# A change to a kernel

A Trainium2 kernel in Tile. Each change is traced through the code before it is run; then its result is given, and at the end why.

## The inputs

From the reference program:

~~~python
D_MODEL = 2048
BATCH = 1
SEQ = 128
DEPTH = 2
DEC_BATCH = 1
DEC_SEQ = 512
PAST_LEN = 128
GRID_W = 64
WIN_R = 8
WIN_C = 16
Q_BLOCK = 128
EPS = 1e-6
ROPE_BASE = 10000.0
N_EVEN = (DEPTH + 1) // 2
N_ODD = DEPTH // 2
NA_DIM = 128
NA_WIDTH = D_MODEL // 2
NA_HEADS = NA_WIDTH // NA_DIM
MLA_NOPE = 128
MLA_ROPE = 64
MLA_V = 128
MLA_WIDTH = D_MODEL // 2
MLA_HEADS = MLA_WIDTH // MLA_V
MLA_Q_LORA = D_MODEL // 4
MLA_KV_LORA = D_MODEL // 8
EVEN_SPLITS = (NA_WIDTH, NA_WIDTH, NA_WIDTH, NA_WIDTH, MLA_Q_LORA, MLA_KV_LORA, MLA_ROPE, MLA_WIDTH)
EVEN_IN = 4 * NA_WIDTH + MLA_Q_LORA + MLA_KV_LORA + MLA_ROPE + MLA_WIDTH
DIFF_HEADS = 8
DIFF_D = D_MODEL // (2 * DIFF_HEADS)
DIFF_WIDTH = 2 * DIFF_HEADS * DIFF_D
ODD_IN = 4 * DIFF_WIDTH
NA_SCALE = NA_DIM ** -0.5
MLA_SCALE = (MLA_NOPE + MLA_ROPE) ** -0.5
DIFF_SCALE = DIFF_D ** -0.5
kernel_name = 'hybrid_diffusion_na_mla_diffattn_step'
~~~

The reference program's inputs, by name, type and shape:

~~~text
x_prompt: float32 [1, 128, 2048]
x_sample: float32 [1, 512, 2048]
cache_na_k: float32 [1, 1, 128, 8, 128]
cache_na_v: float32 [1, 1, 128, 8, 128]
cache_mla_ckv: float32 [1, 1, 128, 256]
cache_mla_kpe: float32 [1, 1, 128, 64]
cache_diff_k: float32 [1, 1, 128, 8, 256]
cache_diff_v: float32 [1, 1, 128, 8, 256]
c: float32 [1, 2048]
c_ctx: float32 [2048]
w_ada: float32 [2, 2048, 6144]
b_ada: float32 [2, 6144]
g_pre: float32 [2, 2048]
g_post: float32 [2, 2048]
w_in_even: float32 [1, 2048, 5952]
w_out_even: float32 [1, 2048, 2048]
na_rpb: float32 [1, 8, 15, 31]
mla_g_q: float32 [1, 512]
mla_w_uq: float32 [1, 512, 1536]
mla_g_kv: float32 [1, 256]
mla_w_ukv: float32 [1, 256, 2048]
w_in_odd: float32 [1, 2048, 8192]
w_out_odd: float32 [1, 2048, 2048]
diff_lambda: float32 [1, 4, 128]
diff_g: float32 [1, 256]
~~~

## The kernel

This version passes the check below. Parts that the changes do not touch are left out, as marked.

~~~python
import math
from contextlib import ExitStack
import concourse.bass as bass
from concourse import mybir
from concourse._compat import with_exitstack
from concourse.masks import make_identity
F32 = mybir.dt.float32
F32R = mybir.dt.float32r
AF = mybir.ActivationFunctionType
ALU = mybir.AluOpType
AX = mybir.AxisListType
D = 2048
NL = 512
NP = 128
NT = NL + NP
NA, NB = 384, 256
NH = NT // 2
GROUPS = ((0, NH), (NH, NH))
HL, HP = NL // 2, NP // 2
KT = D // 128
EPS = 1e-6
GRID_W = 64
ROWS = NL // GRID_W
NA_HEADS = 8
# ... lines 25 to 35 stand in the diff
NA_KE0 = [16, 0, 0, 0]
NA_MASK0 = [0, 256, 256, 640]
NA_RANGE = [(0, 256), (0, 384), (128, 512), (256, 512)]
@with_exitstack
def model(ctx, tc, i, o):
    nc = tc.nc
    cp = ctx.enter_context(tc.tile_pool(name="const", bufs=1))
    dp = ctx.enter_context(tc.tile_pool(name="dram", bufs=1, space=bass.MemoryType.DRAM))
    def pool(name, **kw):
        return tc.tile_pool(name=name, bufs=1, reuse_waits="tile", **kw)
    def space(stack, name, psum=False):
        return stack.enter_context(pool(name, **({"space": bass.MemoryType.PSUM} if psum else {})))
    banks_, keep, even, odd_ = ExitStack(), ExitStack(), ExitStack(), ExitStack()
    pp = space(banks_, "ps0", True)
    wp, ap = space(keep, "w0"), space(even, "act0")
    start_ = ExitStack()
    ap1, mp_ = space(start_, "act1"), space(start_, "mod0")
    xp = None
    mm = nc.tensor.matmul
    sub = ALU.subtract
    twice = ["pj"]
    def bank(tag):
        return pp.tile([128, 1024 if tag in ("sc", "tr") else 512], F32, tag=tag, bufs=2 if tag in twice else 1, name=tag)
    def cycle(*tags):
        while True:
            for tag in tags:
                t = bank(tag)
                yield t[:, :512]
                if tag in ("sc", "tr"):
                    yield t[:, 512:]
    def half2(t):
        return t.rearrange("p (h n) -> p h n", h=2)
    def hi_lo(src, hi, lo):
        nc.scalar.copy(out=hi, in_=src)
        nc.vector.tensor_tensor(out=lo, in0=src, in1=hi.bitcast(F32), op=sub)
    def load_raw(src, n=1024, parts=1):
# ... lines 72 to 76 left out
    def w_split(src=None, n=1024, raw=None):
# ... lines 78 to 108 left out
    u_dram = [[dp.tile([2, 128, NT], F32, name=f"u{l}_dram{k}") for k in range(KT // 2)] for l in range(2)]
    x1_dram = dp.tile([5, 128, D], F32, name="x1_dram")
    g_dram = [dp.tile([32, 128], F32, name=f"g_dram{l}") for l in range(2)]
    qm_dram = [dp.tile([128, NT], F32, name=f"qm_dram{b}") for b in range(12)]
    cf_dram = [dp.tile([128, NT], F32, name=f"cf_dram{b}") for b in range(7)]
    h_dram = [dp.tile([KT, 128, 2, NH], F32, name=f"h_dram{l}") for l in range(2)]
    pj_dram = [{k: [dp.tile([128, NT], F32, name=f"pj{l}_{k}{b}") for b in range((8, 16)[l])] for k in ("kqvgm", "kqvg")[l]}
# ... lines 116 to 118 left out
    def flat_act():
        return [ap.tile([128, KT * NA], F32R, tag=f"act0{x}", name=f"act0{x}") for x in "hl"]
# ... lines 121 to 126 left out
    def rstd_small(pool, ss, n, width, tag, bufs=2):
# ... lines 128 to 131 left out
        nc.vector.tensor_scalar(out=v, in0=ss, scalar1=1.0 / width, scalar2=EPS, op0=ALU.mult, op1=ALU.add)
        nc.gpsimd.tensor_tensor(out=y, in0=v, in1=nhalf[:, :n], op=ALU.pow)
        nc.vector.tensor_tensor(out=z, in0=y, in1=y, op=ALU.mult)
        nc.vector.tensor_tensor(out=z, in0=z, in1=v, op=ALU.mult)
        nc.vector.tensor_scalar(out=z, in0=z, scalar1=-0.5, scalar2=1.5, op0=ALU.mult, op1=ALU.add)
        nc.vector.tensor_tensor(out=y, in0=y, in1=z, op=ALU.mult)
        return y
    def transpose_to(ps, src, nblk):
        for b in range(nblk):
            nc.tensor.transpose(out=ps[:, b * 128:(b + 1) * 128], in_=src[:, b * 128:(b + 1) * 128], identity=ident)
    def ada(l, chunks, small="ada"):
        ps = bank("ada")
        for x, n in enumerate(chunks):
            for q in range(4):
                raw = mp_.tile([128, 1024], F32, tag="araw", bufs=ARAWB, name="araw")
                nc.sync.dma_start(out=raw, in_=i["wada"][l, n, q])
# ... lines 148 to 154 stand in the diff
        pt = bank(small)
        transpose_to(pt, ad, 4)
        s = mp_.tile([128, 4, 2], F32, tag="ads", bufs=2, name="ads")
        nc.vector.tensor_reduce(out=s, in_=pt[:, :512].rearrange("p (b j m) -> p b m j", b=4, j=4)[:, :, 0:2, :],
                                op=ALU.add, axis=AX.X)
        for x, n in enumerate(chunks):
            k0 = (n % 8) * 2
            dst = (shift, gscale, gate.rearrange("p m k -> p k m"))[n // 8][:, k0:k0 + 2, :]
            nc.vector.tensor_tensor(out=dst, in0=s[:, 2 * x:2 * x + 2], in1=bada[:, l, 2 * n:2 * n + 2, :], op=ALU.add)
            if n >= 16:
                nc.vector.tensor_tensor(out=dst, in0=dst, in1=gpost[:, l, k0:k0 + 2, :], op=ALU.mult)
            elif n >= 8:
                nc.vector.scalar_tensor_tensor(out=dst, in0=dst, scalar=1.0, in1=gpre[:, l, k0:k0 + 2, :],
                                               op0=ALU.add, op1=ALU.mult)
        if chunks[-1] == 23:
            pt = bank(small)
            nc.tensor.transpose(out=pt[:32, :128], in_=gate.rearrange("p m k -> p (m k)"), identity=ident)
            grow = mp_.tile([128, 512], F32, tag="ad", bufs=1, name="grow")[:32, :128]
            nc.scalar.copy(out=grow, in_=pt[:32, :128])
            nc.sync.dma_start(out=g_dram[l], in_=grow)
        yield
    def run(gen):
        for _ in gen:
            pass
    side = iter(())
    def side_step(n=1):
        for _ in range(n):
            next(side, None)
    def passes(hi, lo, ah, al):
        return ((hi, ah), (hi, al), (lo, ah))
    def nat_mms(outs, toks, wh, wl, first, last):
        for (out, opens), (ah, al) in zip(outs, toks):
            for n, (a, w) in enumerate(((ah, wh), (ah, wl), (al, wh))):
                mm(out, lhsT=a, rhs=w, start=(first and n == 0 and opens), stop=(last and n == 2),
                   skip_group_check=True)
    def softmax(pool, src, dst, z, shape3=False):
        m = pool.tile([128, 1], F32, tag="smm", bufs=4, name="smm")
        nc.vector.tensor_reduce(out=m, in_=src, op=ALU.max, axis=AX.XY if shape3 else AX.X, negate=True)
        nc.scalar.activation(out=dst, in_=src, func=AF.Exp, bias=m, accum_out=z)
    def rope(pool, xs, cos, sin, width, out):
        hw = width // 2
        for b in range(0, 128, width):
            for a, c in ((b, b + hw), (b + hw, b)):
                nc.vector.tensor_tensor(out=out[a:a + hw], in0=xs[c:c + hw], in1=sin[c:c + hw], op=ALU.mult)
        nc.vector.tensor_tensor(out=xs, in0=xs, in1=cos, op=ALU.mult)
        nc.vector.tensor_tensor(out=out, in0=out, in1=xs, op=ALU.add)
    act0, spare = first_half()
    act = [act0, [ap1.tile([128, KT, NH], F32R, tag=f"act1{x}", name=f"act1{x}") for x in "hl"]]
    first = ada(0, (0, 8), "po")
    with pool("x") as sp:
        trs = cycle("tr", "sc")
        xt = [sp.tile([128, D], F32, tag="x", bufs=5, name="x") for _ in range(5)]
# ... lines 207 to 210 left out
        for t, x in enumerate(xt):
# ... lines 212 to 217 left out
            nc.vector.tensor_tensor(out=ss, in0=ss2[:, 0:1], in1=ss2[:, 1:2], op=ALU.add)
            r = rstd_small(sp, ss, 1, D, "r")
            dg = mp_.tile([128, 128], F32, tag="dg", bufs=2, name="dg")
            nc.vector.tensor_scalar(out=dg, in0=ident, scalar1=r, scalar2=None, op0=ALU.mult)
            for kb in range(4):
                pt = next(trs)
                for b in range(4):
                    c = (kb * 4 + b) * 128
                    mm(pt[:, b * 128:(b + 1) * 128], lhsT=x[:, c:c + 128], rhs=dg, start=True, stop=True)
                ks = slice(kb * 4, (kb + 1) * 4)
                pt = pt.rearrange("p (k n) -> p k n", k=4)
                if t < 4:
                    hi_lo(pt, *[y[:, ks, (t % 2) * 128:(t % 2 + 1) * 128] for y in act[t // 2]])
# ... lines 231 to 239 stand in the diff
        accs = cycle("pj", "sc", "po", "pj")
        for p in range(8):
            if p == 0:
                run(first)
            ws = [w_split(i["wS"][p, :, 0:1024]), w_split(i["wS"][p, :, 1024:1792], 768)]
            ht = cfp.tile([128, 2, NT], F32, tag="ht", bufs=2, name="ht")
            for kk in range(2):
                k = 2 * p + kk
                for g, (n0, n) in enumerate(GROUPS):
                    for m, sl in ((0, slice(0, HL)), (1, slice(HL, NH))):
                        hk = ht[:, kk, n0 + sl.start:n0 + sl.stop]
                        nc.scalar.activation(out=hk, in_=act[g][0].bitcast(F32)[:, k, sl], func=AF.Identity,
                                             scale=gscale[:, k, m:m + 1], bias=shift[:, k, m:m + 1])
                        nc.vector.scalar_tensor_tensor(out=hk, in0=act[g][1].bitcast(F32)[:, k, sl],
                                                       scalar=gscale[:, k, m:m + 1], in1=hk, op0=ALU.mult, op1=ALU.add)
            ks = slice(2 * p, 2 * p + 2)
            for g, (n0, n) in enumerate(GROUPS):
                hi_lo(ht[:, :, n0:n0 + n], act[g][0][:, ks], act[g][1][:, ks])
            nc.sync.dma_start(out=h_dram[0][ks].rearrange("k p h n -> p k (h n)"), in_=ht)
            if p < 7:
                run(ada(0, (p + 1, 9 + p), "tr"))
            for b in range(7):
                hi, lo = ws[b // 4]
                for g, (n0, n) in enumerate(GROUPS):
                    ps = next(accs)
                    for kk in range(2):
                        c = ((b % 4) * 2 + kk) * 128
                        for x, (w, a) in enumerate(passes(hi, lo, *act[g])):
                            mm(ps[:, :n], lhsT=w[:, c:c + 128], rhs=a[:, 2 * p + kk],
                               start=(kk == 0 and x == 0), stop=(kk == 1 and x == 2))
                    dst = cf[b][:, n0:n0 + n]
                    if p == 0:
                        nc.scalar.copy(out=dst, in_=ps[:, :n])
                    else:
                        nc.vector.tensor_tensor(out=dst, in0=dst, in1=ps[:, :n], op=ALU.add)
# ... lines 275 to 300 left out
    def project_pairs(l, B0, spare, early):
        with pool(f"operands{l}") as sp:
# ... lines 303 to 308 left out
            src = h_dram[l].rearrange("k p h n -> p k h n")
# ... lines 310 to 339 left out
    def products(l, ops, spare, early):
        nonlocal pp
        groups, NE_ = PAIRS[l], NE[l]
        for _ in early:
# ... lines 344 to 347 left out
        with pool(f"str{l}") as sp:
# ... lines 349 to 389 left out
            def rope_steps(xs, kind, b):
# ... lines 391 to 394 left out
                ps = pj_dram[1][kind][b][:, NL:].rearrange("p (h n) -> p h n", h=2)
# ... lines 396 to 404 left out
                scale = DIFF_SCALE if kind == "q" else 1.0
# ... lines 406 to 421 left out
            def store1(kind, b, half, src, add):
                xs = xp.tile([128, NH], F32, tag="xs1", bufs=2, name="xs1")
                if half == 0:
                    nc.scalar.copy(out=xs, in_=src)
                    src = xs
# ... lines 427 to 433 left out
                ps = slice(half * HP, (half + 1) * HP)
# ... lines 435 to 442 left out
            for n in range(n_all):
# ... lines 444 to 447 left out
                r0, b0, r1, b1, _ = groups[g]
                if x == 0:
                    banks = [bank(t)[:, :NH] for t in ("b0", "b1", "pj")]
# ... lines 451 to 454 left out
                product(out, ws.pop(0), ops[PRODUCTS[x]], x in (0, 1, 3) or (is_early and x == 6))
                if x == (2 if is_early else 3):
                    xs = sp.tile([128, 2, NH], F32, tag="xs", name="xs")
                    nc.vector.tensor_tensor(out=xs[:, 0], in0=stash if is_early else out, in1=s_part[0], op=ALU.add)
                if x < 3:
                    nc.scalar.copy(out=s_part[x], in_=out)
                elif x == 4:
                    store1(r1, b1, 1, out, s_part[1])
                elif x == 5:
                    nc.vector.tensor_tensor(out=xs[:, 1], in0=out, in1=s_part[2], op=ALU.add)
                    new = (rope_steps if l else plain_steps)(xs, r0, b0)
                    next(new)
# ... lines 467 to 471 left out
                next(rope, None)
            for _ in rope:
                pass
    xp = space(even, "xs")
    project_pairs(0, act0, spare, early_products(0, act0))
    even.close()
    banks_.close()
    pp = space(banks_, "ps1", True)
    twice[:] = ["sc"]
    mctx = ExitStack()
    mp_ = space(mctx, "mod1")
# ... lines 483 to 494 stand in the diff
    nc.sync.dma_start(out=gkv, in_=i["gkv"])
    ckh = mp.tile([128, 2, 768], F32R, name="ckh")
    ckl = mp.tile([128, 2, 768], F32R, name="ckl")
    kps = mp.tile([128, NT], F32R, name="kps")
    kpf = mp.tile([128, 128], F32, name="kpf")
    nc.sync.dma_start(out=gsub, in_=i["diff_g"])
    nc.vector.tensor_scalar(out=gsub, in0=gsub, scalar1=(1.0 - LAM_INIT) * 0.5, scalar2=None, op0=ALU.mult)
    with pool("lam") as lp:
        lamb = lp.tile([128, 4, 128], F32, name="lamb")
        nc.sync.dma_start(out=lamb, in_=i["lam"].partition_broadcast(128))
        lam2 = lp.tile([128, 2], F32, name="lam2")
        for s in range(2):
            nc.vector.tensor_tensor(out=lamb[:, 2 * s], in0=lamb[:, 2 * s], in1=lamb[:, 2 * s + 1], op=ALU.mult)
            nc.vector.tensor_reduce(out=lam2[:, s:s + 1], in_=lamb[:, 2 * s], op=ALU.add, axis=AX.X)
        nc.scalar.activation(out=lam2, in_=lam2, func=AF.Exp)
        nc.vector.tensor_tensor(out=nlam, in0=lam2[:, 1:2], in1=lam2[:, 0:1], op=sub)
        nc.vector.tensor_scalar(out=nlam, in0=nlam, scalar1=-LAM_INIT, scalar2=None, op0=ALU.add)
    with pool("mla1") as m1:
        rtab = m1.tile([128, 2, NL], F32, name="rtab")
        nc.sync.dma_start(out=rtab, in_=i["rope_mla"])
        cqh = m1.tile([128, 4, NT], F32R, name="cqh")
        cql = m1.tile([128, 4, NT], F32R, name="cql")
        def latent_norm(fs, width, g, emit):
            pss = bank("po")
            acc = m1.tile([128, NT], F32, tag="acc", name="acc")
            nc.scalar.activation(out=acc, in_=fs[0], func=AF.Square)
            for f in fs[1:]:
                sq = m1.tile([128, NT], F32, tag="sq", bufs=1, name="sq")
                nc.scalar.activation(out=sq, in_=f, func=AF.Square)
                nc.vector.tensor_tensor(out=acc, in0=acc, in1=sq, op=ALU.add)
            for t in range(5):
                mm(pss[:, 8 * t:8 * t + 8], lhsT=acc[:, t * 128:(t + 1) * 128], rhs=ones[:, :8],
# ... lines 527 to 541 left out
        def emit_kv(b, f):
            nc.sync.dma_start(out=o["ckvT"][b], in_=f[:, NL:])
            hi_lo(f, ckh[:, b, 128:768], ckl[:, b, 128:768])
        latent_norm(cf[4:6], 256, gkv, emit_kv)
        raw = load_raw(i["ckv_ctxT"], 256).rearrange("p (x c) -> p x c", x=8)
        for b in range(2):
            hi_lo(raw[:, b], ckh[:, b, 0:128], ckl[:, b, 0:128])
        def stack_hi_lo(src, dst):
            nc.scalar.copy(out=dst, in_=src)
            nc.vector.tensor_tensor(out=dst[64:], in0=src[64:], in1=dst[64:].bitcast(F32), op=sub)
        xs = cf[6]
        nc.sync.dma_start(out=o["kpeT"], in_=xs[0:64, NL:])
        nc.vector.tensor_copy(out=kpf, in_=xs[:, NL:])
        rr = m1.tile([128, NT], F32, tag="sq", name="rr")[:, :NL]
        rope(m1, xs[:, :NL], rtab[:, 0], rtab[:, 1], 64, rr)
        stack_hi_lo(rr, kps[:, 128:NT])
        raw = load_raw(i["kpe_ctxT"], 128)
        stack_hi_lo(raw[:, :128], kps[:, 0:128])
        accs = cycle("sc", "po", "tr")
        for c in range(6):
            hi, lo = w_split(i["w_uq"][c])
            for b in range(2):
                blk = 2 * c + b
                xs = cfp.tile([128, NT], F32, tag=f"cf{blk % 4}", name="xs")
                for n0, n in ((0, 384), (384, 256)):
                    ps = next(accs)
                    for k in range(4):
                        w0 = (b * 4 + k) * 128
                        for x, (w, a) in enumerate(passes(hi, lo, cqh, cql)):
                            mm(ps[:, :n], lhsT=w[:, w0:w0 + 128], rhs=a[:, k, n0:n0 + n],
                               start=(k == 0 and x == 0), stop=(k == 3 and x == 2))
                    nc.scalar.activation(out=xs[:, n0:n0 + n], in_=ps[:, :n], func=AF.Copy, scale=MLA_SCALE)
                if blk >= 8:
                    rr = m1.tile([128, NT], F32, tag="sq", name="rr")[:, :NL]
                    rope(m1, xs[:, :NL], rtab[:, 0], rtab[:, 1], 64, rr)
                    nc.sync.dma_start(out=qm_dram[blk][:, :NL], in_=rr)
# ... lines 578 to 588 stand in the diff
        x = {}
        if e2 == 0:
            x["w"] = load_raw(i["w_ukv"][p])
            x["qpp"] = m2.tile([128, 128], F32, tag="qpp", bufs=2, name="qpp")
            nc.sync.dma_start(out=x["qpp"], in_=qm_dram[8 + p][:, NL:])
        x["q"] = load_raw(None)
        nc.sync.dma_start(out=x["q"][:, :NL], in_=qm_dram[hd][:, :NL])
        for h in range(2):
            nc.sync.dma_start(out=x["q"][64 * h:64 * h + 64, NL:], in_=qm_dram[8 + p][rows, :NL])
        x["qp"] = m2.tile([128, 128], F32, tag="qp", bufs=2, name="qp")
        nc.sync.dma_start(out=x["qp"], in_=qm_dram[hd][:, NL:])
# ... lines 600 to 644 stand in the diff
        vs = slice(e2 * 128, e2 * 128 + 128)
        if e2 == 0:
            P["w"] = hi, lo = w_split(raw=x["w"])
            P["qpp"] = x["qpp"]
            bg, sm = bank("sc"), bank("tr")
            outs = [(bg[:, t * 256:(t + 1) * 256], t % 2 == 0) for t in range(4)]
            outs += [(sm[:, :256], True), (sm[:, 256:512], False)]
            for b in range(2):
                toks = [(ckh[:, b, t * 128:(t + 1) * 128], ckl[:, b, t * 128:(t + 1) * 128]) for t in range(6)]
                c = slice(512 + b * 256, 768 + b * 256)
                nat_mms(outs, toks, hi[:, c], lo[:, c], b == 0, b == 1)
            P["v"] = vh, vl = [m2.tile([128, 5, 256], F32R, tag=f"v{n}", name=f"v{n}") for n in "hl"]
            P["vp"] = m2.tile([128, 256], F32, tag="vp", name="vp")
            hi_lo(bg.rearrange("p (t c) -> p t c", t=4), vh[:, 0:4], vl[:, 0:4])
            hi_lo(sm[:, :256], vh[:, 4], vl[:, 4])
            nc.scalar.copy(out=P["vp"], in_=sm[:, 256:512])
        (hi, lo), (vh, vl), vp, qpp = P["w"], P["v"], P["vp"], P["qpp"]
        rows = slice(64 * e2, 64 * e2 + 64)
        qh, ql, qph, qpl = [m2.tile([128, NL], F32R, tag=n, name=n) for n in ("qh", "ql", "qph", "qpl")]
        hi_lo(x["q"][:, :NL], qh, ql)
        hi_lo(x["q"][:, NL:], qph, qpl)
        kh, kl = [m2.tile([128, 768], F32R, tag=n, name=n) for n in ("kh", "kl")]
        kf = m2.tile([128, 128], F32, tag="kf", name="kf")
        ps = half2(bank("sc"))
        for h in range(2):
            for b in range(2):
                w0 = (e2 * 2 + b) * 128
                for n, (w, a) in enumerate(passes(hi[:, w0:w0 + 128], lo[:, w0:w0 + 128], ckh, ckl)):
                    mm(ps[:, h, :384], lhsT=w, rhs=a[:, b, h * 384:(h + 1) * 384], start=(b == 0 and n == 0),
                       stop=(b == 1 and n == 2))
        hi_lo(ps[:, :, :384], half2(kh), half2(kl))
        nc.scalar.copy(out=kf, in_=ps[:, 1, 256:384])
        H = {}
        def unit(t):
            s = {}
            qs = slice(t * 128, (t + 1) * 128)
            def scores():
                ps = half2(bank("sc"))
                seq = [(qh[:, qs], kh), (qh[:, qs], kl), (ql[:, qs], kh), (qph[:, qs], kps), (qpl[:, qs], kps)]
                for h in range(2):
                    for n, (q, k) in enumerate(seq):
                        mm(ps[:, h, :NH], lhsT=q, rhs=k[:, h * NH:(h + 1) * NH], start=(n == 0), stop=(n == 4))
                s["e"] = e = m2.tile([128, NT], F32, tag="e", bufs=3, name="e")
                z = m2.tile([128, 1], F32, tag="z", bufs=4, name="z")
                softmax(m2, ps[:, :, :NH], half2(e), z, True)
                normalised(e, z)
            def turned():
                if t % 2 == 0:
                    H["p"] = [m2.tile([128, 5, 256], F32R, tag=f"pt{n}", name=f"pt{n}") for n in "hl"]
                pt = bank("tr")
                transpose_to(pt, s["e"], 5)
                c = slice((t % 2) * 128, (t % 2 + 1) * 128)
                hi_lo(pt[:, :NT].rearrange("p (t c) -> p t c", t=5), *[y[:, :, c] for y in H["p"]])
            def values():
                if t % 2 == 0:
                    return
                if t == 1:
                    H["po"] = bank("po")
                po = H["po"]
                for b in range(5):
                    for n, (v, pr) in enumerate(passes(vh, vl, *H["p"])):
                        mm(po[:, (t - 1) * 128:(t + 1) * 128], lhsT=v[:, b, vs], rhs=pr[:, b],
                           start=(b == 0 and n == 0), stop=(b == 4 and n == 2))
                if t == 3:
                    gated(po, x["sg"], slice(0, NL))
# ... lines 710 to 799 stand in the diff
    OUT_TILES = ((0, 1, 4), (2, 3))
    def out_tok(a, t):
        c = {0: 0, 1: 128, 4: 256, 2: 0, 3: 128}[t]
        return [x[:, :, c:c + 128] for x in a[t in OUT_TILES[1]]]
    def out_proj(l, korder, x_src, early=None):
        nonlocal wp, ap
        with ExitStack() as octx:
            if l:
                wp, ap = (octx.enter_context(pool(n, side="right")) for n in ("w2", "act2"))
            op = space(octx, f"out{l}")
            ua, act0, gen = [tuple(x.rearrange("p (k n) -> p k n", k=KT) for x in flat_act()), None], None, iter(())
            def load_u(g, k0, per):
# ... lines 812 to 815 left out
                for j in range(0, per, 2):
                    for c, n0, m in ((0, 0, 256), (256, 512, 128)) if g == 0 else ((0, 256, 256),):
                        nc.sync.dma_start(out=rr[:, j:j + 2, c:c + m],
                                          in_=u_dram[l][(k + j) // 2][:, :, n0:n0 + m].rearrange("k p n -> p k n"))
                hi_lo(rr, ua[g][0][:, k:k + per], ua[g][1][:, k:k + per])
            gt = [op.tile([128, D], F32, tag=f"G{m}", name=f"G{m}") for m in range(2)]
            later = []
            for g, tiles in enumerate(OUT_TILES):
                y = op.tile([128, len(tiles), D], F32, tag=f"y{g}", name=f"y{g}")
                ssy = op.tile([128, len(tiles), 4], F32, tag=f"ssy{g}", name=f"ssy{g}")
                for n in range(4):
                    sl = slice(n * 512, (n + 1) * 512)
                    if g == 1 and n == (1 if l == 1 else 3):
                        xt = op.tile([128, 3, D], F32, tag="y0", name="xt")
                        for j, t in enumerate(tiles):
                            nc.sync.dma_start(out=xt[:, j], in_=x_src[t])
                    if n % 2 and not (l == 1 and g == 1 and n == 3):
                        sc = bank("sc")
                        outs = [sc[:, :512], sc[:, 512:]]
# ... lines 835 to 853 left out
                    if g == 0 and n == 0:
                        for m in range(2):
                            src = g_dram[l][16 * m:16 * m + 16].rearrange("(o k) d -> o (k d)", o=1)
                            nc.sync.dma_start(out=gt[m], in_=src.partition_broadcast(128))
                    if g == 0 and n == 1:
                        ua[1] = tuple(op.tile([128, KT, NB], F32R, tag=f"u1{x}", name=f"u1{x}") for x in "hl")
# ... lines 860 to 862 left out
                        junk = op.tile([128, 512], F32, tag="xn", bufs=2, name="junk")
# ... lines 864 to 884 left out
    def finish_tok(l, op, t, y, ssy, x_src, xt=None, act0=None):
# ... lines 886 to 908 left out
        def next_act():
            for h in range(4):
                xn = op.tile([128, 512], F32, tag="xn", bufs=2, name="xn")
# ... lines 912 to 916 left out
                for kk in range(4):
                    k = h * 4 + kk
                    src = pt[:, kk * 128:(kk + 1) * 128]
                    if h % 2:
                        nc.scalar.activation(out=ht[:, kk], in_=src, func=AF.Identity,
                                             scale=gscale[:, k, m:m + 1], bias=shift[:, k, m:m + 1])
# ... lines 923 to 942 left out
    with ExitStack() as ctx1:
# ... lines 944 to 950 left out
        side = (x for n in range(0, 8, 2) for x in ada(1, (16 + n, 17 + n), "ada"))
        LOADED = ("rc0", "rc1", "khl0", "khl1", "qhl0", "qhl1", "rv", "pf", "rcv")
        def dt(shape, name, bufs=1, dtype=F32):
# ... lines 954 to 980 left out
        def start_head(hd, x):
            qk = []
# ... lines 983 to 988 left out
            vh, vl = dt([128, 6, 256], "vh", 2, F32R), dt([128, 6, 256], "vl", 2, F32R)
# ... lines 990 to 1001 left out
        def scores(H, t):
            z = dt([128, 2], "z", 4)
            es = []
            if t == 4:
                ps = bank("po")
                for s in range(2):
                    mm(ps[:, s * 128:(s + 1) * 128], lhsT=H["pf"][:, 2 + s], rhs=H["pf"][:, s], start=True, stop=True)
            for s in range(2):
                e = dt([128, NT], f"e{s}", 3)
                if t == 4:
                    e = e[:, :128]
                    softmax(dpool, ps[:, s * 128:(s + 1) * 128], e, z[:, s:s + 1])
                else:
                    ps = half2(bank("sc"))
                    kh, kl, qh, ql = H["qk"][s]
                    qs = slice(t * 128, (t + 1) * 128)
                    for h in range(2):
                        for n, (q, k) in enumerate(passes(qh, ql, kh, kl)):
                            mm(ps[:, h, :NH], lhsT=q[:, qs], rhs=k[:, h * NH:(h + 1) * NH], start=(n == 0), stop=(n == 2))
                    softmax(dpool, ps[:, :, :NH], half2(e), z[:, s:s + 1], True)
                es.append(e)
            return dict(H=H, t=t, z=z, e=es)
# ... lines 1024 to 1029 left out
        def transposed(u):
            nk = 1 if u["t"] == 4 else 5
# ... lines 1032 to 1035 left out
        def values(u):
            H, t = u["H"], u["t"]
            nk, v0 = (1, 5) if t == 4 else (5, 0)
            po = bank("po")
            for k in range(nk):
                ks = slice(k * 128, (k + 1) * 128)
                for n, (a, v) in enumerate(passes(*u["a"], *H["v"])):
                    mm(po[:, :256], lhsT=a[:, ks], rhs=v[:, v0 + k], start=(k == 0 and n == 0), stop=(k == nk - 1 and n == 2))
            on = H["on"]
            junk = dt([128, 256], "junk", 2)
            nc.scalar.activation(out=junk, in_=po[:, :256], func=AF.Square, accum_out=H["sso"][:, t:t + 1])
            nc.scalar.copy(out=on[:, t], in_=po[:, :256])
            if t == 4:
                r = rstd_small(dpool, H["sso"], 5, 256, "r")
                for t in range(5):
                    nc.vector.tensor_scalar(out=on[:, t], in0=on[:, t], scalar1=r[:, t:t + 1], scalar2=None, op0=ALU.mult)
        def end_head(H):
            for b in range(2):
                pt = bank("tr")
                for t in range(5):
                    nc.tensor.transpose(out=pt[:, t * 128:(t + 1) * 128], in_=H["on"][:, t, b * 128:(b + 1) * 128], identity=ident)
                u = dt([128, NT], "u", 2)
                nc.vector.scalar_tensor_tensor(out=u, in0=pt[:, :NT], scalar=gsub[:, b:b + 1], in1=H["x"]["g"][:, b],
                                               op0=ALU.mult, op1=ALU.mult)
                (nc.gpsimd if H["hd"] == DIFF_HEADS - 1 else nc.sync).dma_start(out=u_dram[1][H["hd"]][b], in_=u)
        raw = load_head(0)
        H = None
        late, ends = [], []
        def step(u=None):
            if late:
                transposed(late[0])
            if u is not None:
                combine(u)
            if ends:
                values(ends.pop(0))
            if late:
                ends.append(late.pop(0))
            if u is not None:
                late.append(u)
        for hd in range(DIFF_HEADS):
            last, H = H, start_head(hd, raw)
            for t in range(5):
                u = scores(H, t)
                if t == 1 and hd + 1 < DIFF_HEADS:
                    raw = load_head(hd + 1)
# ... lines 1081 to 1088 stand in the diff
        run(side)
    twice[:] = ["pj"]
    pp = space(banks_, "ps2", True)
    out_proj(1, list(range(16)), x1_dram)
    banks_.close()
_OUTS = {
    "y": (5, 128, D), "na_kT": (8, 128, 128), "na_v": (128, 1024), "ckvT": (2, 128, 128),
    "kpeT": (64, 128), "diff_kT": (16, 128, 128), "diff_vT": (16, 128, 128),
}
def _rope_tables(np, dims, n_rep):
    half = dims // 4
# ... lines 1100 to 1111 left out
def _na_mask(np):
    out = []
    for b, nk, ke0 in ((0, 32, 16), (1, 48, 0), (3, 32, 0)):
        m = np.full((16, 8, nk, 8), -3.0e38, np.float32)
        for cl in range(16):
            c = 16 * b + cl
            cs = min(max(c - 8, 0), GRID_W - 16)
            for k in range(nk):
                kc = 16 * b + ke0 + k - 16
                if cs <= kc < cs + 16:
                    m[cl, :, k, :] = 0.0
        out.append(m.reshape(128, nk * 8))
# ... lines 1124 to 1127 left out
def _lay(inp, np):
# ... lines 1129 to 1149 left out
    kk = ukv[:, :, :, :, 0].transpose(2, 1, 3, 0, 4).reshape(4, 128, 512)
# ... lines 1151 to 1178 left out
def kernel(**inputs):
# ... lines 1180 to 1197 left out
    na_v = g["na_v"].reshape(1, 1, 128, 8, 128)
# ... lines 1199 to 1203 left out
~~~

## The check

Each version is built for the chip and then run in the instruction-level simulator with its race detector on. The run must end, and the outputs must be finite and agree with the reference within bounds. A version can fail by a data race, a semaphore race, a deadlock, NaN or inf, wrong values, a read of memory that it has not written, or a refusal by the build. The simulator fills memory that was never written with NaN and refuses most reads of bytes that still belong to an earlier tile. Tile gives a tile its slot at its first write; tiles of one tag take their slots in the order in which the code first writes them, while other ready work may be reordered; a deadlock over slots is found when the kernel is built.

## Change 1, to the kernel above

~~~diff
--- before.py
+++ after.py
@@ -25,11 +25,11 @@
 MLA_HEADS = 8
 DIFF_HEADS = 8
 LAM_INIT = 0.8 - 0.6 * math.exp(-0.3 * 1)
-KORDER0 = [b for p in range(4) for b in (8 + 2 * p, 9 + 2 * p, 2 * p, 2 * p + 1)]
+KORDER0 = [b for p in range(4) for b in (2 * p, 2 * p + 1, 8 + 2 * p, 9 + 2 * p)]
 NA_SCALE = 128 ** -0.5
 MLA_SCALE = 192 ** -0.5
 DIFF_SCALE = 128 ** -0.5
-WB, ARAWB = 3, 3
+WB, ARAWB = 3, 5
 NE = (20, 28)
 NE1 = (4, 8)
 NA_WIN = [(0, 2), (0, 3), (1, 3), (2, 2)]
@@ -148,7 +148,7 @@
                 for kk in range(4):
                     mm(ps[32 * kk:32 * kk + 32, x * 256:(x + 1) * 256], lhsT=c_s[:, 4 * q + kk, :],
                        rhs=raw[:, kk * 256:(kk + 1) * 256], start=(q == 0), stop=(q == 3))
-                yield
+            yield
         ad = mp_.tile([128, 512], F32, tag="ad", bufs=1, name="ad")
         nc.scalar.copy(out=ad, in_=ps)
         yield
@@ -231,9 +231,8 @@
                 else:
                     for h in range(2):
                         hi_lo(pt[:, :, h * HP:(h + 1) * HP], *[y[:, ks, HL:] for y in act[h]])
-            if t >= 1:
-                for _ in range(2):
-                    next(first, None)
+            if t >= 2:
+                next(first, None)
     with pool("cf") as cfp:
         cf = [cfp.tile([128, NT], F32, tag=f"cf{b}", name=f"cf{b}") for b in range(7)]
         nc.sync.dma_start(out=gpost, in_=i["gpost"])
@@ -483,12 +482,125 @@
     make_cond()
     side = (x for l, c in [(0, (16 + n, 17 + n)) for n in range(0, 8, 2)] + [(1, (n, 8 + n)) for n in range(8)]
             for x in ada(l, c))
+    na_ = ExitStack()
+    np_ = na_.enter_context(pool("na", side="right"))
+    mask = np_.tile([128, 896], F32, name="mask")
+    nc.sync.dma_start(out=mask, in_=i["na_mask"])
+    def load_na(hd):
+        x = {}
+        x["braw"] = np_.tile([128, 8, 48], F32, tag="braw", bufs=2, name="braw")
+        for kr in range(8):
+            nc.sync.dma_start(out=x["braw"][:, kr, :], in_=bass.AP(
+                i["rpb"].tensor, 64 + hd * 465 + kr * 31 - 16, [[1, 16], [31, 8], [1, 48]]))
+        for name, src, n in (("kc", i["na_kcT"][hd], 128), ("qf", pj_dram[0]["q"][hd], NT), ("kf", pj_dram[0]["k"][hd], NT),
+                             ("vf", pj_dram[0]["v"][hd], NT), ("vc", i["na_vc"][:, hd * 128:(hd + 1) * 128], 128),
+                             ("sg", pj_dram[0]["g"][hd], NT)):
+            x[name] = np_.tile([128, n], F32, tag=name, bufs=2, name=name)
+            nc.sync.dma_start(out=x[name], in_=src)
+        return x
+    def gated(ps, sg, sl):
+        nc.vector.scalar_tensor_tensor(out=sg[:, sl], in0=ps, scalar=0.5, in1=sg[:, sl], op0=ALU.mult, op1=ALU.mult)
+    def normalised(e, z):
+        nc.vector.reciprocal(out=z, in_=z)
+        nc.scalar.activation(out=e, in_=e, func=AF.Copy, scale=z)
+    def prompt_unit(pool_, qk, vp, sg, k):
+        s = {}
+        def scores():
+            ps = bank("sc")
+            for n, (q, kk) in enumerate(qk):
+                mm(ps[:, :128], lhsT=q, rhs=kk, start=(n == 0), stop=(n == len(qk) - 1))
+            s["e"] = e = pool_.tile([128, 128], F32, tag="ep", name="ep")
+            z = pool_.tile([128, 1], F32, tag="z", bufs=4, name="z")
+            softmax(pool_, ps[:, :128], e, z)
+            nc.vector.reciprocal(out=z, in_=z)
+            nc.vector.tensor_scalar(out=e, in0=e, scalar1=z, scalar2=None, op0=ALU.mult)
+        def turned():
+            pt = bank("tr")
+            transpose_to(pt, s["e"], 1)
+            s["t"] = pool_.tile([128, 128], F32, tag="et", name="et")
+            nc.scalar.copy(out=s["t"], in_=pt[:, :128])
+        def values():
+            po = bank("po")
+            mm(po[:, :128], lhsT=vp, rhs=s["t"], start=True, stop=True)
+            gated(po[:, :128], sg, slice(NL, NT))
+            nc.sync.dma_start(out=u_dram[0][k // 2][k % 2], in_=sg)
+        return scores, turned, values
+    def start_na(hd, x):
+        bm = np_.tile([128, 896], F32, tag="bm", name="bm")
+        braw, kc, qf, kf, vf, sg = [x[n] for n in ("braw", "kc", "qf", "kf", "vf", "sg")]
+        for m0, ke0, nk in ((0, 16, 256), (256, 0, 384), (640, 0, 256)):
+            b0 = braw.ap
+            rev = bass.AP(braw.tensor, braw.offset + 7 * 48 + 47 - ke0, [list(b0[0]), [-1, nk // 8], [-48, 8]])
+            nc.vector.tensor_tensor(out=bm[:, m0:m0 + nk].rearrange("p (c r) -> p c r", r=8),
+                                    in0=rev, in1=mask[:, m0:m0 + nk].rearrange("p (c r) -> p c r", r=8), op=ALU.add)
+        nc.scalar.activation(out=qf, in_=qf, func=AF.Copy, scale=NA_SCALE)
+        qh, ql, kh, kl = [np_.tile([128, NL], F32R, tag=n, name=n) for n in ("qh", "ql", "kh", "kl")]
+        hi_lo(qf[:, :NL], qh, ql)
+        hi_lo(kf[:, :NL], kh, kl)
+        vh, vl = [np_.tile([128, 5, 128], F32R, tag=f"v{n}", name=f"v{n}") for n in "hl"]
+        vp = np_.tile([128, 128], F32, tag="vp", bufs=2, name="vp")
+        pt = bank("tr")
+        transpose_to(pt, vf, 5)
+        hi_lo(pt[:, :NL].rearrange("p (t c) -> p t c", t=4), vh[:, 0:4], vl[:, 0:4])
+        nc.scalar.copy(out=vp, in_=pt[:, NL:NT])
+        nc.sync.dma_start(out=o["na_v"][:, hd * 128:(hd + 1) * 128], in_=vp)
+        hi_lo(x["vc"], vh[:, 4], vl[:, 4])
+        H = {}
+        def unit(b):
+            s = {}
+            qs = slice(b * 128, (b + 1) * 128)
+            t0, nt = NA_WIN[b]
+            n = nt * 128
+            def scores():
+                ps = bank("sc")
+                for x, (q, k) in enumerate(passes(qh, ql, kh, kl)):
+                    mm(ps[:, :n], lhsT=q[:, qs], rhs=k[:, t0 * 128:t0 * 128 + n], start=(x == 0), stop=(x == 2))
+                mm(ps[:, 512:640], lhsT=qf[:, qs], rhs=kc, start=True, stop=True)
+                s["e"] = e = np_.tile([128, NL], F32, tag="e", bufs=3, name="e")
+                z = np_.tile([128, 1], F32, tag="z", bufs=4, name="z")
+                nc.vector.tensor_tensor(out=e[:, :n], in0=ps[:, :n], in1=bm[:, NA_MASK0[b]:NA_MASK0[b] + n], op=ALU.add)
+                nc.scalar.copy(out=e[:, n:n + 128], in_=ps[:, 512:640])
+                softmax(np_, e[:, :n + 128], e[:, :n + 128], z)
+                normalised(e[:, :n + 128], z)
+            def turned():
+                if b == 0:
+                    H["p"] = [np_.tile([128, 5, NL], F32R, tag=f"pt{n}", name=f"pt{n}") for n in "hl"]
+                pth, ptl = H["p"]
+                pt = bank("tr")
+                transpose_to(pt, s["e"], nt + 1)
+                hi_lo(pt[:, :n].rearrange("p (t c) -> p t c", t=nt), pth[:, t0:t0 + nt, qs], ptl[:, t0:t0 + nt, qs])
+                hi_lo(pt[:, n:n + 128], pth[:, 4, qs], ptl[:, 4, qs])
+            def values():
+                if b < 3:
+                    return
+                po = bank("po")
+                for t in (4, 0, 1, 2, 3):
+                    lo_, hi_ = (0, NL) if t == 4 else NA_RANGE[t]
+                    for n, (v, pr) in enumerate(passes(vh, vl, *H["p"])):
+                        mm(po[:, lo_:hi_], lhsT=v[:, t], rhs=pr[:, t, lo_:hi_],
+                           start=(t == 4 and n == 0), stop=(t == 3 and n == 2), skip_group_check=True)
+                gated(po, sg, slice(0, NL))
+            return scores, turned, values
+        return [unit(b) for b in range(4)] + [prompt_unit(np_, [(qf[:, NL:], kf[:, NL:])], vp, sg, hd)]
+    late, ends = [], []
+    def even_step(u=None):
+        if u is not None:
+            u[0]()
+        if late:
+            late[0][1]()
+        if ends:
+            ends.pop(0)[2]()
+        if late:
+            ends.append(late.pop(0))
+        if u is not None:
+            late.append(u)
     mp = space(mctx, "mla0")
     pre_ = ExitStack()
     cfp = space(pre_, "cf1")
     cf = [cfp.tile([128, NT], F32, tag=f"cf{b}", name=f"cf{b}") for b in range(7)]
-    for b in range(7):
-        nc.sync.dma_start(out=cf[b], in_=cf_dram[b])
+    for b in (4, 5, 0, 1, 2, 3, 6):
+        nc.gpsimd.dma_start(out=cf[b], in_=cf_dram[b])
+    lead = start_na(0, load_na(0))
     gq = mp.tile([128, 4], F32, name="gq")
     gkv = mp.tile([128, 2], F32, name="gkv")
     nc.sync.dma_start(out=gq, in_=i["gq"])
@@ -578,11 +690,10 @@
                     nc.sync.dma_start(out=qm_dram[blk][:, NL:], in_=xs[:, NL:])
                 else:
                     nc.sync.dma_start(out=qm_dram[blk], in_=xs)
-                side_step()
+            if c < 5:
+                even_step(lead[c])
     pre_.close()
-    m2, np_ = space(mctx, "mla2"), space(mctx, "na")
-    mask = np_.tile([128, 896], F32, name="mask")
-    nc.sync.dma_start(out=mask, in_=i["na_mask"])
+    m2 = space(mctx, "mla2")
     def load_mla(hd):
         p, e2 = hd // 2, hd % 2
         rows = slice(64 * e2, 64 * e2 + 64)
@@ -600,45 +711,6 @@
         x["sg"] = m2.tile([128, NT], F32, tag="sg", bufs=2, name="sg")
         nc.sync.dma_start(out=x["sg"], in_=pj_dram[0]["m"][hd])
         return x
-    def load_na(hd):
-        x = {}
-        x["braw"] = np_.tile([128, 8, 48], F32, tag="braw", bufs=2, name="braw")
-        for kr in range(8):
-            nc.sync.dma_start(out=x["braw"][:, kr, :], in_=bass.AP(
-                i["rpb"].tensor, 64 + hd * 465 + kr * 31 - 16, [[1, 16], [31, 8], [1, 48]]))
-        for name, src, n in (("kc", i["na_kcT"][hd], 128), ("qf", pj_dram[0]["q"][hd], NT), ("kf", pj_dram[0]["k"][hd], NT),
-                             ("vf", pj_dram[0]["v"][hd], NT), ("vc", i["na_vc"][:, hd * 128:(hd + 1) * 128], 128),
-                             ("sg", pj_dram[0]["g"][hd], NT)):
-            x[name] = np_.tile([128, n], F32, tag=name, bufs=2, name=name)
-            nc.sync.dma_start(out=x[name], in_=src)
-        return x
-    def gated(ps, sg, sl):
-        nc.vector.scalar_tensor_tensor(out=sg[:, sl], in0=ps, scalar=0.5, in1=sg[:, sl], op0=ALU.mult, op1=ALU.mult)
-    def normalised(e, z):
-        nc.vector.reciprocal(out=z, in_=z)
-        nc.scalar.activation(out=e, in_=e, func=AF.Copy, scale=z)
-    def prompt_unit(pool_, qk, vp, sg, k):
-        s = {}
-        def scores():
-            ps = bank("sc")
-            for n, (q, kk) in enumerate(qk):
-                mm(ps[:, :128], lhsT=q, rhs=kk, start=(n == 0), stop=(n == len(qk) - 1))
-            s["e"] = e = pool_.tile([128, 128], F32, tag="ep", name="ep")
-            z = pool_.tile([128, 1], F32, tag="z", bufs=4, name="z")
-            softmax(pool_, ps[:, :128], e, z)
-            nc.vector.reciprocal(out=z, in_=z)
-            nc.vector.tensor_scalar(out=e, in0=e, scalar1=z, scalar2=None, op0=ALU.mult)
-        def turned():
-            pt = bank("tr")
-            transpose_to(pt, s["e"], 1)
-            s["t"] = pool_.tile([128, 128], F32, tag="et", name="et")
-            nc.scalar.copy(out=s["t"], in_=pt[:, :128])
-        def values():
-            po = bank("po")
-            mm(po[:, :128], lhsT=vp, rhs=s["t"], start=True, stop=True)
-            gated(po[:, :128], sg, slice(NL, NT))
-            nc.sync.dma_start(out=u_dram[0][k // 2][k % 2], in_=sg)
-        return scores, turned, values
     P = {}
     def start_mla(hd, x):
         e2 = hd % 2
@@ -710,90 +782,24 @@
             return scores, turned, values
         kpf_ = kpf[rows]
         return [unit(t) for t in range(4)] + [prompt_unit(m2, [(x["qp"], kf), (qpp[rows], kpf_)], vp[:, vs], x["sg"], 8 + hd)]
-    def start_na(hd, x):
-        bm = np_.tile([128, 896], F32, tag="bm", name="bm")
-        braw, kc, qf, kf, vf, sg = [x[n] for n in ("braw", "kc", "qf", "kf", "vf", "sg")]
-        for m0, ke0, nk in ((0, 16, 256), (256, 0, 384), (640, 0, 256)):
-            b0 = braw.ap
-            rev = bass.AP(braw.tensor, braw.offset + 7 * 48 + 47 - ke0, [list(b0[0]), [-1, nk // 8], [-48, 8]])
-            nc.vector.tensor_tensor(out=bm[:, m0:m0 + nk].rearrange("p (c r) -> p c r", r=8),
-                                    in0=rev, in1=mask[:, m0:m0 + nk].rearrange("p (c r) -> p c r", r=8), op=ALU.add)
-        nc.scalar.activation(out=qf, in_=qf, func=AF.Copy, scale=NA_SCALE)
-        qh, ql, kh, kl = [np_.tile([128, NL], F32R, tag=n, name=n) for n in ("qh", "ql", "kh", "kl")]
-        hi_lo(qf[:, :NL], qh, ql)
-        hi_lo(kf[:, :NL], kh, kl)
-        vh, vl = [np_.tile([128, 5, 128], F32R, tag=f"v{n}", name=f"v{n}") for n in "hl"]
-        vp = np_.tile([128, 128], F32, tag="vp", bufs=2, name="vp")
-        pt = bank("tr")
-        transpose_to(pt, vf, 5)
-        hi_lo(pt[:, :NL].rearrange("p (t c) -> p t c", t=4), vh[:, 0:4], vl[:, 0:4])
-        nc.scalar.copy(out=vp, in_=pt[:, NL:NT])
-        nc.sync.dma_start(out=o["na_v"][:, hd * 128:(hd + 1) * 128], in_=vp)
-        hi_lo(x["vc"], vh[:, 4], vl[:, 4])
-        H = {}
-        def unit(b):
-            s = {}
-            qs = slice(b * 128, (b + 1) * 128)
-            t0, nt = NA_WIN[b]
-            n = nt * 128
-            def scores():
-                ps = bank("sc")
-                for x, (q, k) in enumerate(passes(qh, ql, kh, kl)):
-                    mm(ps[:, :n], lhsT=q[:, qs], rhs=k[:, t0 * 128:t0 * 128 + n], start=(x == 0), stop=(x == 2))
-                mm(ps[:, 512:640], lhsT=qf[:, qs], rhs=kc, start=True, stop=True)
-                s["e"] = e = np_.tile([128, NL], F32, tag="e", bufs=3, name="e")
-                z = np_.tile([128, 1], F32, tag="z", bufs=4, name="z")
-                nc.vector.tensor_tensor(out=e[:, :n], in0=ps[:, :n], in1=bm[:, NA_MASK0[b]:NA_MASK0[b] + n], op=ALU.add)
-                nc.scalar.copy(out=e[:, n:n + 128], in_=ps[:, 512:640])
-                softmax(np_, e[:, :n + 128], e[:, :n + 128], z)
-                normalised(e[:, :n + 128], z)
-            def turned():
-                if b == 0:
-                    H["p"] = [np_.tile([128, 5, NL], F32R, tag=f"pt{n}", name=f"pt{n}") for n in "hl"]
-                pth, ptl = H["p"]
-                pt = bank("tr")
-                transpose_to(pt, s["e"], nt + 1)
-                hi_lo(pt[:, :n].rearrange("p (t c) -> p t c", t=nt), pth[:, t0:t0 + nt, qs], ptl[:, t0:t0 + nt, qs])
-                hi_lo(pt[:, n:n + 128], pth[:, 4, qs], ptl[:, 4, qs])
-            def values():
-                if b < 3:
-                    return
-                po = bank("po")
-                for t in (4, 0, 1, 2, 3):
-                    lo_, hi_ = (0, NL) if t == 4 else NA_RANGE[t]
-                    for n, (v, pr) in enumerate(passes(vh, vl, *H["p"])):
-                        mm(po[:, lo_:hi_], lhsT=v[:, t], rhs=pr[:, t, lo_:hi_],
-                           start=(t == 4 and n == 0), stop=(t == 3 and n == 2), skip_group_check=True)
-                gated(po, sg, slice(0, NL))
-            return scores, turned, values
-        return [unit(b) for b in range(4)] + [prompt_unit(np_, [(qf[:, NL:], kf[:, NL:])], vp, sg, hd)]
-    late, ends = [], []
-    def even_step(u=None):
-        if u is not None:
-            u[0]()
-        if late:
-            late[0][1]()
-        if ends:
-            ends.pop(0)[2]()
-        if late:
-            ends.append(late.pop(0))
-        if u is not None:
-            late.append(u)
-    loads = [(load_mla(0), load_na(0))]
+    loads = [(load_mla(0), load_na(1))]
     n_unit = 0
     for hd in range(8):
         xm, xn = loads.pop()
-        for t, units in enumerate(zip(start_mla(hd, xm), start_na(hd, xn))):
+        for t, units in enumerate(zip(start_mla(hd, xm), start_na(hd + 1, xn) if hd < 7 else [None] * 5)):
             if t == 1 and hd < 7:
-                loads.append((load_mla(hd + 1), load_na(hd + 1)))
+                loads.append((load_mla(hd + 1), load_na(hd + 2) if hd < 6 else None))
             for u in units:
-                even_step(u)
-                side_step(1 + n_unit % 2)
-                n_unit += 1
+                if u is not None:
+                    even_step(u)
+                    if n_unit % 5 < 4:
+                        side_step()
+                    n_unit += 1
     even_step()
     even_step()
     run(side)
     mctx.close()
+    na_.close()
     banks_.close()
     twice[:] = ["pj"]
     pp = space(banks_, "ps2", True)
@@ -1081,8 +1087,8 @@
                 step(u)
                 if t == 3 and last:
                     end_head(last)
-                if hd:
-                    side_step(1 + (t == 4))
+                if hd and t % 2 == 0:
+                    side_step()
         step()
         step()
         end_head(H)
~~~

### Trace

1. Hunks in diff order.
 - Constants: `KORDER0` reordered; `ARAWB` 3→5, tag `araw`.
 - `ada`: `yield` moves from once per `q` to once per chunk.
 - x loop: `first` stepped once for `t >= 2`, not twice for `t >= 1`.
 - After `make_cond()`: pool `na` opens on the right side before `mla0`. `load_na`, `start_na`, `gated`, `normalised`, `prompt_unit` and `even_step` move up.
 - `cf` loads go to `nc.gpsimd` in another order; `lead = start_na(0, load_na(0))`.
 - w_uq loop: `side_step()` becomes `even_step(lead[c])` for `c < 5` (tags `sc`, `tr`, `po`).
 - Main loop: neighbourhood head `hd + 1` beside MLA head `hd`; `[None] * 5` at hd = 7; side steps rarer; `na_.close()`.
 - Odd loop: `side_step()` on even `t`.

2. `KORDER0`. Old p=0 gives 8, 9, 0, 1; new gives 0, 1, 8, 9. Both are permutations of 0..15 made of adjacent even/odd pairs, and `load_u` reads `u_dram[l][(k + j) // 2]` in pairs. The lines choosing `per` are left out. A span of 4 from `k=8` would not have covered 0 and 1 in the old order, so spans above 2 do not arise in the loads that follow `KORDER0`.

3. `ada` yields. One call now yields 2 (chunks) + 1 (`ad` copy) + 1 (end) = 4, formerly 8 + 2 = 10. `first` gets 3 steps at t = 2, 3, 4, reaching the `ad` copy, and `run(first)` finishes it before `gscale` is used. Even side: 12 calls × 4 = 48 yields against 75 units × 4/5 = 60 steps, then `run(side)`. Odd side: 4 × 4 = 16 against 7 × 3 = 21. No consumer precedes its producer.

4. Space. `araw` grows by 2 × 4096 = 8192 bytes per partition. `na` holds about 75,000 bytes: mask 3584, braw 3072, the five kc/qf/kf/vf/sg loads with vc 22,528 minus nothing shared, bm 3584, q/k splits 8192, v splits 5120, vp 1024, e 6144, pt 20,480, ep and et 1024. Correction: kc and vc are 1024 each and qf, kf, vf, sg 5120 each, so the loads are 2048 + 20,480 = 22,528, and the sum is 74,752 plus small tiles. It now coexists with `mla1` and `cf1` (about 47,600 printed bytes), while `mla2` (about 52,200) already coexisted with it. The tiles of `w0` and of `const` are in left-out lines, so a total cannot be formed and no refusal is shown.

5. New sources. `load_na(0)` reads `pj_dram[0]` after `project_pairs(0, ...)`, `i["rpb"]` and `i["na_kcT"]`, all written or supplied earlier. `mask` is loaded before `start_na(0)`. The `cf` loads move F32 to F32 on the GpSimd queue; the Trainium skill allows plain copies from that queue, and no PSUM is involved. These close.

6. Does `cycle("sc", "po", "tr")` leave a half-used tile while `even_step` takes the same tag? The cycle has five outputs (sc a, sc b, po, tr a, tr b), four per `c`.
 - c=0 ends at tr a; `even_step(lead[0])` only scores, taking `sc`, so no new `tr` comes before tr b.
 - c=1: tr b, sc a, sc b, po. c=2: tr a, tr b, sc a, sc b. No half is pending.
 - c=3: po, tr a, tr b, sc a. One `sc` half is pending; `lead[3]` scores takes the second of two `sc` slots, since `twice[:] = ["sc"]`.
 - c=4: sc b, po, tr a, tr b. c=5 ends at tr a, and `accs` is not used again.
 No slot cycle arises.

7. After `lead`: `late` holds head 0's prompt unit, `ends` holds its unit 3. `start_na(1)` then writes new single-slot `vh`, `vl` in code before unit 3's `values()` reads the old ones. Can this lock? The old tiles' last readers are matmuls in the first `even_step(u)` of hd 0. They need `po`, whose next tile in tag order is theirs, and `H["p"]`, already written. Nothing they need follows `start_na(1)`, so they are ready work that can go ahead of the waiting write. `values()` takes head 0's `vh` and `H` by closure, so the names are right. `sg` and `vp` have two slots, and head 0's prompt `values()` precedes `load_na(2)` at t=1. This closes.

8. Middle trip, hd = 3: steps run mla0, na0, mla1, na1, mla2, na2, and so on. In MLA `turned`, `if t % 2 == 0: H["p"] = [...]` makes new `pth`, `ptl` for each pair, and `values` reads `*H["p"]` when called. For mla1 (step index 2), `turned` comes at index 3 and `values` at index 4. For mla2 (index 4), `turned` comes at index 5. So mla1 reads before the rebinding. The NA units in between supply that distance.

9. Last trip, hd = 7: `[None] * 5` and `if u is not None` leave only MLA units. Does the distance survive? At entry `late` = [na4 of head 7], `ends` = [mla4 of hd 6].
 - step mla0: na4 turned; mla4 values; `ends`=[na4], `late`=[mla0].
 - step mla1: mla0 turned, making `H["p"]` tile A and writing columns 0:128; na4 values; `ends`=[mla0].
 - step mla2: mla1 turned, writing A columns 128:256; mla0 `values` returns as t is even; `ends`=[mla1], `late`=[mla2].
 - step mla3: scores; then `late[0][1]()` is mla2 `turned`, rebinding `H["p"]` to new tile B and writing only B columns 0:128; then `ends.pop(0)[2]()` is mla1 `values`.

10. That `values` has t=1, takes `H["po"] = bank("po")`, and issues `mm(po[:, (t - 1) * 128:(t + 1) * 128], lhsT=v[:, b, vs], rhs=pr[:, b], ...)` with `pr` from `passes(vh, vl, *H["p"])`. It now reads all 256 columns of B. Columns 128:256 of B are written only by mla3 `turned`, run in the first trailing `even_step()`. Can an earlier B write cover them? The only writes are `hi_lo(..., *[y[:, :, c] for y in H["p"]])` with `c` = 0:128 for t=2. They stay unwritten in B; in the one-slot tags `pth`, `ptl` those bytes still belong to tile A.

11. Could ordering hide it? The read precedes mla3's write in code, so the dependency holds that write until after the read; reordering cannot put it first. There is no deadlock: A's accessors have all been issued, A is released, and B gets its slot. Without the refusal, queries 0:256 of head 7 would use the wrong probabilities as well.

12. `lead` is also a single-kind sequence, but NA `turned` makes `H["p"]` only for `b == 0` and `values` acts at b=3, so rebinding does not occur there. `mctx.close()` before `na_.close()` concerns opposite sides and closes.

13. Weighing: the space sum stays open for lack of lines, and the bank and slot questions close. Step 10 is certain on every schedule: dropping the NA units at hd = 7 makes mla1's value matmuls read half of a tile not yet written. The forecast is a refused read of another tile's leftover bytes.

Verdict before the run: it reads memory that it has not written, or goes out of bounds (chance of passing: 4 in 100).

### Result

The version read memory that it had not written, or went out of bounds.

~~~text
RuntimeError: Attempt to read data for sbuf tensor pth_11573 (id: 1442) accessed memory that's potentially conflicting with
  - pth_11515 (line 765, id: 1434)
~~~

## Trying a fix

Steps 9 and 10 found this fault: `pth_11573` (id 1442) is their tile B and `pth_11515` (line 765, id 1434) their tile A. A repair can run the first pair's `values` before the second pair's `turned` rebinds `H["p"]`; one swap in `even_step` supplies that without another tile.

~~~diff
--- before.py
+++ after.py
@@ -587,8 +587,8 @@
         if u is not None:
             u[0]()
+        if ends:
+            ends.pop(0)[2]()
         if late:
             late[0][1]()
-        if ends:
-            ends.pop(0)[2]()
         if late:
             ends.append(late.pop(0))
~~~

At head 7 the step that scores unit 3 now runs unit 1's `values` on tile A, complete since the step before, and then unit 2's `turned` makes B. Unit 3 fills B before its own `values`. `ends` still holds only units turned a step earlier. No tile, bank or byte is added. The `po` and `tr` orders within each tag stay as they were. What remains is a fault in the later, unreached odd layer. Chance of passing: 90 in 100.

The patched version passed the check.

The run confirms that `values` ahead of `turned` closes the fault and that the new order brings no second one in the simulator; the patched version was not run on a chip. The swap cures it and keeps every part of the change. `values` still looks up `H["p"]` when called, so its safety rests on the order in `even_step`.

## Why change 1 failed

A name looked up at call time must be read before it is rebound to a tile that does not hold what the reader needs. Here the rule comes from the code, where `values` unpacks `*H["p"]` only when called; the message confirms it.

In the kernel before the change, a neighbourhood unit stood between successive MLA units, so unit 1's `values` ran before unit 2's `turned`.

On a chip, the same program would apply unit 2's probabilities to head 7's queries 0:128, so the output would be wrong there; columns 128:256 of the one slot would still hold unit 1's own probabilities, left by the previous pair (inferred from the code, not run).

The trace in hindsight. Steps 9 and 10 decided it. Step 9 holds, and so does step 10's finding that unit 1 reads columns of B that are not yet written. One clause of step 10 is false: unit 3's `turned` is not "run in the first trailing `even_step()`". It runs one step earlier, in the `even_step(u)` that scores head 7's prompt unit, because `late` then holds unit 3. That is still after unit 1's `values`, so the forecast does not change.

Step 11 has a false sentence: "queries 0:256 of head 7 would use the wrong probabilities as well". The new pair takes the previous pair's only slot, and columns 128:256 there still hold what unit 1's own `turned` wrote, so only queries 0:128 would be wrong. Step 4's sum holds: its items (3584, 3072, 22,528, 3584, 8192, 5120, 1024, 6144, 20,480, 1024) add up to 74,752.

Steps 2 and 4 met left-out lines. The build reached simulation, settling the space doubt and step 7's slot-deadlock doubt, and the patched version's pass bears out the values that the reordered `KORDER0` yields.

To carry over. When a change removes units from an interleaved software pipeline, replay the last trip for late lookups such as `H["p"]`: check that each reader runs before the name is rebound to a later pair's tile, whether or not that tile is fully written.
